# Start-up phase rescheduled: modulation rows, norm sums, first weight loads, and the scale-and-shift of context and latent input

A Trainium2 kernel in Tile, reviewed for correctness before it was run.

## The reference

~~~python
import jax, jax.numpy as jnp
from jax import lax
import numpy as np
D_MODEL = 1024
BATCH = 1
SEQ = 1024
DEPTH = 2
CTX_LEN = 256
GRID_W = 64
N_EVEN = (DEPTH + 1) // 2
N_ODD = DEPTH // 2
RET_HEADS = 4
RET_DK = 128
RET_DV = 128
RET_CHUNK = 128
ATT_HEADS = 4
ATT_KV_HEADS = 2
ATT_HD = 128
Q_BLOCK = 128
ROPE_BASE = 10000.0
CM_WIDTH = 1024
CM_GROUPS = 8
CM_GROUP_DIM = CM_WIDTH // CM_GROUPS
CM_CHUNK = 128
FF_HIDDEN = 4 * D_MODEL
EPS = 1e-6
AB_SIZES = (RET_HEADS * RET_DK, RET_HEADS * RET_DK, RET_HEADS * RET_DV, RET_HEADS * RET_DV,
            ATT_HEADS * ATT_HD, ATT_KV_HEADS * ATT_HD, ATT_KV_HEADS * ATT_HD)
AB_IN_W = sum(AB_SIZES)
AB_OUT_W = RET_HEADS * RET_DV + ATT_HEADS * ATT_HD
kernel_name = 'hybrid_retention_gqa_chunkmlp_dit'
def rms_norm(x, g):
    xf = x.astype(jnp.float32)
    y = xf * lax.rsqrt(jnp.mean(xf * xf, axis=-1, keepdims=True) + EPS)
    return (y * g.astype(jnp.float32)).astype(x.dtype)
def modulate(h, shift, scale):
    return h * (1.0 + scale) + shift
def grid_rope(L, hd):
    rows = L // GRID_W
    row = jnp.repeat(jnp.arange(rows, dtype=jnp.float32), GRID_W)
    col = jnp.tile(jnp.arange(GRID_W, dtype=jnp.float32), rows)
    n_freq = hd // 4
    inv = ROPE_BASE ** (-jnp.arange(n_freq, dtype=jnp.float32) / n_freq)
    ang = jnp.concatenate([row[:, None] * inv[None, :], col[:, None] * inv[None, :]], axis=-1)
    return jnp.cos(ang), jnp.sin(ang)
def apply_rope(x, cos, sin):
    half = x.shape[-1] // 2
    x1, x2 = x[..., :half], x[..., half:]
    cs, sn = cos[None, :, None, :], sin[None, :, None, :]
    out = jnp.concatenate([x1 * cs - x2 * sn, x1 * sn + x2 * cs], axis=-1)
    return out.astype(x.dtype)
def split_heads(t, n, d):
    return t.reshape(t.shape[0], t.shape[1], n, d)
def split_ab(p):
    out, start = [], 0
    for s in AB_SIZES:
        out.append(p[..., start:start + s])
        start += s
    return out
def retention_chunkwise(q, k, v, log_gamma, state0):
    B, L, H, dk = q.shape
    dv = v.shape[-1]
    C = RET_CHUNK
    N = L // C
    qc = q.reshape(B, N, C, H, dk)
    kc = k.reshape(B, N, C, H, dk)
    vc = v.reshape(B, N, C, H, dv)
    pos = jnp.arange(C, dtype=jnp.float32)
    rel = pos[:, None] - pos[None, :]
    decay = jnp.where((rel >= 0)[None], jnp.exp(jnp.maximum(rel, 0.0)[None] * log_gamma[:, None, None]), 0.0)
    scores = jnp.einsum('bnihd,bnjhd->bnhij', qc, kc) * decay
    intra = jnp.einsum('bnhij,bnjhe->bnihe', scores, vc)
    k_decay = jnp.exp((C - 1.0 - pos)[:, None] * log_gamma[None, :])
    q_decay = jnp.exp((pos + 1.0)[:, None] * log_gamma[None, :])
    chunk_decay = jnp.exp(C * log_gamma)[None, :, None, None]
    chunk_kv = jnp.einsum('bnjhd,jh,bnjhe->nbhde', kc, k_decay, vc)
    def step(state, kv_n):
        return chunk_decay * state + kv_n, state
    state_final, state_prev = lax.scan(step, state0, chunk_kv)
    cross = jnp.einsum('bnihd,nbhde->bnihe', qc, state_prev) * q_decay[None, None, :, :, None]
    return (intra + cross).reshape(B, L, H, dv), state_final
def retention_out(o, g):
    B, L, H, dv = o.shape
    of = o.astype(jnp.float32)
    mu = jnp.mean(of, axis=-1, keepdims=True)
    var = jnp.mean(jnp.square(of - mu), axis=-1, keepdims=True)
    y = ((of - mu) * lax.rsqrt(var + EPS)).reshape(B, L, H * dv)
    return y.astype(g.dtype) * jax.nn.silu(g)
def block_attention(q, k, v):
    B, Lq, H, hd = q.shape
    KV = k.shape[2]
    G = H // KV
    nb = Lq // Q_BLOCK
    scale = hd ** -0.5
    qb = q.reshape(B, nb, Q_BLOCK, KV, G, hd).transpose(1, 0, 2, 3, 4, 5)
    def one_block(qi):
        s = jnp.einsum('bqkgd,bskd->bkgqs', qi, k).astype(jnp.float32) * scale
        p = jax.nn.softmax(s, axis=-1)
        return jnp.einsum('bkgqs,bskd->bqkgd', p.astype(v.dtype), v)
    o = lax.map(one_block, qb)
    return o.transpose(1, 0, 2, 3, 4, 5).reshape(B, Lq, H * hd)
def mix_ab(h_lat, h_ctx, w_in, w_out, ret_decay, q_g, k_g):
    B, L, _ = h_lat.shape
    cos_r, sin_r = grid_rope(L, RET_DK)
    cos_a, sin_a = grid_rope(L, ATT_HD)
    lat = split_ab(h_lat @ w_in)
    ctx = split_ab(h_ctx @ w_in)
    flip = lambda t: jnp.flip(t, axis=1)
    rq_l = apply_rope(split_heads(lat[0], RET_HEADS, RET_DK), cos_r, sin_r)
    rk_l = apply_rope(split_heads(lat[1], RET_HEADS, RET_DK), cos_r, sin_r) * (RET_DK ** -0.5)
    rv_l = split_heads(lat[2], RET_HEADS, RET_DV)
    rq_c = split_heads(ctx[0], RET_HEADS, RET_DK)
    rk_c = split_heads(ctx[1], RET_HEADS, RET_DK) * (RET_DK ** -0.5)
    rv_c = split_heads(ctx[2], RET_HEADS, RET_DV)
    log_gamma = jax.nn.log_sigmoid(ret_decay.astype(jnp.float32))
    zero = jnp.zeros((B, RET_HEADS, RET_DK, RET_DV), jnp.float32)
    oc_f, st_f = retention_chunkwise(rq_c, rk_c, rv_c, log_gamma[0], zero)
    ol_f, _ = retention_chunkwise(rq_l, rk_l, rv_l, log_gamma[0], st_f)
    oc_b, st_b = retention_chunkwise(flip(rq_c), flip(rk_c), flip(rv_c), log_gamma[1], zero)
    ol_b, _ = retention_chunkwise(flip(rq_l), flip(rk_l), flip(rv_l), log_gamma[1], st_b)
    ret_l = retention_out(ol_f + flip(ol_b), lat[3])
    ret_c = retention_out(oc_f + flip(oc_b), ctx[3])
    aq_l = apply_rope(rms_norm(split_heads(lat[4], ATT_HEADS, ATT_HD), q_g), cos_a, sin_a)
    ak_l = apply_rope(rms_norm(split_heads(lat[5], ATT_KV_HEADS, ATT_HD), k_g), cos_a, sin_a)
    av_l = split_heads(lat[6], ATT_KV_HEADS, ATT_HD)
    aq_c = rms_norm(split_heads(ctx[4], ATT_HEADS, ATT_HD), q_g)
    ak_c = rms_norm(split_heads(ctx[5], ATT_KV_HEADS, ATT_HD), k_g)
    av_c = split_heads(ctx[6], ATT_KV_HEADS, ATT_HD)
    att_l = block_attention(aq_l, jnp.concatenate([ak_c, ak_l], axis=1), jnp.concatenate([av_c, av_l], axis=1))
    att_c = block_attention(aq_c, ak_c, av_c)
    out_l = jnp.concatenate([ret_l, att_l], axis=-1) @ w_out
    out_c = jnp.concatenate([ret_c, att_c], axis=-1) @ w_out
    return out_l, out_c
def mix_chunk_mlp(h, w_in, v_g, w_s, b_s, w_out):
    B, L, _ = h.shape
    z = jax.nn.gelu(h @ w_in)
    u, v = z[..., :CM_WIDTH], z[..., CM_WIDTH:]
    v = rms_norm(v, v_g)
    vc = v.reshape(B, L // CM_CHUNK, CM_CHUNK, CM_GROUPS, CM_GROUP_DIM)
    sv = jnp.einsum('gpq,bnqgd->bnpgd', w_s, vc) + b_s.T[None, None, :, :, None]
    return (u * sv.reshape(B, L, CM_WIDTH)) @ w_out
def sq_relu_mlp(h, w1, w2):
    return jnp.square(jax.nn.relu(h @ w1)) @ w2
def setup_inputs(seed: int = 0) -> dict:
    key = jax.random.key(seed)
    ks = jax.random.split(key, 24)
    f32 = jnp.float32
    def nrm(k, shape, scale):
        return jax.random.normal(k, shape, f32) * scale
    def gain(k, shape):
        return 1.0 + 0.01 * jax.random.normal(k, shape, f32)
    base = 1.0 - 2.0 ** (-5.0 - jnp.arange(RET_HEADS, dtype=f32))
    logit = jnp.log(base) - jnp.log1p(-base)
    ret_decay = logit[None, None, :] + 0.05 * jax.random.normal(ks[10], (N_EVEN, 2, RET_HEADS), f32)
    return {
        'x': nrm(ks[0], (BATCH, SEQ, D_MODEL), 1.0),
        'c': nrm(ks[1], (BATCH, D_MODEL), 1.0),
        'ctx': nrm(ks[2], (BATCH, CTX_LEN, D_MODEL), 1.0),
        'c_ctx': nrm(ks[3], (D_MODEL,), 1.0),
        'mod_w': nrm(ks[4], (DEPTH, D_MODEL, 6 * D_MODEL), D_MODEL ** -0.5),
        'mod_b': nrm(ks[5], (DEPTH, 6 * D_MODEL), 0.01),
        'norm1_g': gain(ks[6], (DEPTH, D_MODEL)),
        'norm2_g': gain(ks[7], (DEPTH, D_MODEL)),
        'ab_w_in': nrm(ks[8], (N_EVEN, D_MODEL, AB_IN_W), D_MODEL ** -0.5),
        'ab_w_out': nrm(ks[9], (N_EVEN, AB_OUT_W, D_MODEL), AB_OUT_W ** -0.5),
        'ret_decay': ret_decay,
        'att_q_norm_g': gain(ks[11], (N_EVEN, ATT_HD)),
        'att_k_norm_g': gain(ks[12], (N_EVEN, ATT_HD)),
        'cm_w_in': nrm(ks[13], (N_ODD, D_MODEL, 2 * CM_WIDTH), D_MODEL ** -0.5),
        'cm_v_norm_g': gain(ks[14], (N_ODD, CM_WIDTH)),
        'cm_w_s': nrm(ks[15], (N_ODD, CM_GROUPS, CM_CHUNK, CM_CHUNK), CM_CHUNK ** -0.5),
        'cm_b_s': gain(ks[16], (N_ODD, CM_GROUPS, CM_CHUNK)),
        'cm_w_out': nrm(ks[17], (N_ODD, CM_WIDTH, D_MODEL), CM_WIDTH ** -0.5),
        'ff_w1': nrm(ks[18], (DEPTH, D_MODEL, FF_HIDDEN), D_MODEL ** -0.5),
        'ff_w2': nrm(ks[19], (DEPTH, FF_HIDDEN, D_MODEL), FF_HIDDEN ** -0.5),
    }
def reference(x, c, ctx, c_ctx, mod_w, mod_b, norm1_g, norm2_g, ab_w_in, ab_w_out, ret_decay,
              att_q_norm_g, att_k_norm_g, cm_w_in, cm_v_norm_g, cm_w_s, cm_b_s, cm_w_out, ff_w1, ff_w2):
    silu_c = jax.nn.silu(c)
    silu_cc = jax.nn.silu(c_ctx)
    h_stream = ctx
    for l in range(DEPTH):
        last = l == DEPTH - 1
        is_even = l % 2 == 0
        i = l // 2
        mod_lat = (silu_c @ mod_w[l] + mod_b[l])[:, None, :]
        mod_ctx = silu_cc @ mod_w[l] + mod_b[l]
        sh1, sc1, g1, sh2, sc2, g2 = jnp.split(mod_lat, 6, axis=-1)
        csh1, csc1, cg1, csh2, csc2, cg2 = jnp.split(mod_ctx, 6, axis=-1)
        h_lat = modulate(rms_norm(x, norm1_g[l]), sh1, sc1)
        if is_even or not last:
            h_ctx = modulate(rms_norm(h_stream, norm1_g[l]), csh1, csc1)
        if is_even:
            o_lat, o_ctx = mix_ab(h_lat, h_ctx, ab_w_in[i], ab_w_out[i], ret_decay[i],
                                  att_q_norm_g[i], att_k_norm_g[i])
        else:
            o_lat = mix_chunk_mlp(h_lat, cm_w_in[i], cm_v_norm_g[i], cm_w_s[i], cm_b_s[i], cm_w_out[i])
            if not last:
                o_ctx = mix_chunk_mlp(h_ctx, cm_w_in[i], cm_v_norm_g[i], cm_w_s[i], cm_b_s[i], cm_w_out[i])
        x = x + g1 * o_lat
        x = x + g2 * sq_relu_mlp(modulate(rms_norm(x, norm2_g[l]), sh2, sc2), ff_w1[l], ff_w2[l])
        if not last:
            h_stream = h_stream + cg1 * o_ctx
            h_stream = h_stream + cg2 * sq_relu_mlp(modulate(rms_norm(h_stream, norm2_g[l]), csh2, csc2),
                                                     ff_w1[l], ff_w2[l])
    return x
_drawn_inputs = setup_inputs
def setup_inputs(seed=0):
    import zlib
    import numpy as np
    out = dict(_drawn_inputs(seed))
    spreads = {}
    factors = {'norm1_g': 6.837,
     'norm2_g': 5.456,
     'att_q_norm_g': 8.0,
     'att_k_norm_g': 8.0,
     'cm_v_norm_g': 8.0,
     'cm_b_s': 8.0}
    for name, (base, spread) in spreads.items():
        noise = np.random.default_rng([zlib.crc32(name.encode()), seed]).standard_normal(out[name].shape)
        drawn = base * np.exp(spread * noise) if base else spread * noise
        out[name] = __import__('jax').numpy.asarray(drawn.astype(out[name].dtype))
    for name, factor in factors.items():
        out[name] = (out[name] * factor).astype(out[name].dtype)
    return out
~~~

## The kernel before

This version passed the check below.

Parts that the change does not touch are left out, as marked.

~~~python
import math
from contextlib import ExitStack
import numpy as np
import concourse.bass as bass
import concourse.tile as tile
from concourse import mybir
from concourse.masks import make_identity
F32 = mybir.dt.float32
F32R = mybir.dt.float32r
AF = mybir.ActivationFunctionType
ALU = mybir.AluOpType
AX = mybir.AxisListType
P = 128
D = 1024
KT = D // P
T = 1024
NTT = T // P
TC = 256
H = 512
NH = 4
EPS = 1e-6
SCALE = 128.0 ** -0.5
NHID = 32
NW = 12
NPRO = 8
NMW = 6
WCOL = 2 * H
def hybrid_retention_gqa_chunkmlp_kernel(tc, I, out):
    nc = tc.nc
    PSUM = bass.MemoryType.PSUM
    def open_pool(name, bufs=1, **kw):
        st = ExitStack()
        pool = st.enter_context(tc.tile_pool(name=name, bufs=bufs, **kw))
# ... lines 34 to 36 left out
    sring = [stage.tile([P, WCOL], F32, name=f"st{i}") for i in range(3)]
    snext = [0]
    wpool, close_w = open_pool("wpool")
    wring = [wpool.tile([P, WCOL], F32R, name=f"wr{i}") for i in range(NW)]
# ... lines 41 to 44 left out
    def mm_tile(shape, name):
        if banks:
            return banks[0].tile(shape, F32, tag="b", bufs=8, name=name)
        return psum.tile(shape, F32, tag="mm", bufs=2, name=name)
    def aux_tile(shape, name):
        if banks:
            return banks[0].tile(shape, F32, tag="b", bufs=8, name=name)
        return psum.tile(shape, F32, tag="aux", bufs=4, name=name)
# ... lines 53 to 58 left out
    def mm3(ps, a_hi, a_lo, b_hi, b_lo, first, last, more=False):
        nc.tensor.matmul(ps, lhsT=a_hi, rhs=b_hi, start=first, stop=False, skip_group_check=more)
        nc.tensor.matmul(ps, lhsT=a_hi, rhs=b_lo, start=False, stop=False, skip_group_check=more)
        nc.tensor.matmul(ps, lhsT=a_lo, rhs=b_hi, start=False, stop=last, skip_group_check=more)
    def split(src, hi, lo, eng=nc.vector):
        nc.scalar.copy(hi, src)
        eng.tensor_tensor(lo, src, hi.bitcast(F32), ALU.subtract)
    def load_w(src, name, eng=nc.vector):
        st = st_tile()
        nc.sync.dma_start(st, src)
        hi, lo = w_tile(), w_tile()
        split(st, hi, lo, eng)
        return hi, lo
    ident = const.tile([P, P], F32, name="ident")
    make_identity(nc, ident)
    ones = const.tile([P, 1], F32, name="ones")
    nc.vector.memset(ones, 1.0)
    mhalf = const.tile([P, 8], F32, name="mhalf")
    nc.vector.memset(mhalf, -0.5)
    cc = const.tile([P, KT, 2], F32, name="cc")
    nc.sync.dma_start(cc, I["cc"])
    modb = const.tile([P, 2, 48], F32, name="modb")
    nc.sync.dma_start(modb, I["modb"])
    gains = const.tile([P, 5, KT], F32, name="gains")
    nc.sync.dma_start(gains, I["gains"])
    scc = const.tile([P, KT, 2], F32, name="scc")
    nc.scalar.activation(scc, cc, AF.Silu)
    start, close_start = open_pool("start", side="right")
    startx, close_startx = open_pool("startx", side="right")
    ctx_t = start.tile([P, KT, TC], F32, name="ctx_t")
    x_t = [startx.tile([P, T], F32, tag="x0", bufs=8, name=f"x0_{k}") for k in range(KT)]
    nc.sync.dma_start(ctx_t, I["ctxT"].rearrange("(k p) t -> p k t", p=P))
    sh1 = const.tile([P, 2, KT], F32, name="sh1")
    gs1 = const.tile([P, 2, KT], F32, name="gs1")
    def mod_cols(part, dst):
        rsb = start.tile([2, D], F32, tag="rsb", bufs=1, name=f"rsb{part}")
        nc.scalar.copy(rsb, rows[part])
        mcol = aux_tile([P, 8, 2], f"mcol{part}")
        for j in range(8):
            nc.tensor.transpose(mcol[:, j, :], rsb[:, j * P:(j + 1) * P], ident[:2, :2])
        for s in range(2):
            nc.vector.tensor_tensor(dst[:, s, :], mcol[:, :, s], modb[:, 0, part * 8:part * 8 + 8], ALU.add)
            if part == 1:
                nc.vector.scalar_tensor_tensor(dst[:, s, :], dst[:, s, :], 1.0, gains[:, 0, :], ALU.add, ALU.mult)
    mods = {}
    mpool = []
    def mod_steps(todo):
        for l, part in todo:
            acc = mpool[0].tile([P, D], F32, tag="macc", bufs=1, name=f"macc{l}{part}")
            for k in range(KT):
                st = st_tile()
                nc.sync.dma_start(st, I["mod_w"][l, k * P:(k + 1) * P, part * D:(part + 1) * D])
                if k == 0:
                    nc.vector.tensor_scalar(acc, st, scc[:, k, 0:1], None, ALU.mult)
                else:
                    nc.vector.scalar_tensor_tensor(acc, st, scc[:, k, 0:1], acc, ALU.mult, ALU.add)
                yield 1
            col = const.tile([P, KT], F32, name=f"mcol{l}{part}")
            for hf in range(2):
                tp = aux_tile([P, 4, P], f"mtp{l}{part}{hf}")
                for j in range(4):
                    nc.tensor.transpose(tp[:, j, :], acc[:, (hf * 4 + j) * P:(hf * 4 + j + 1) * P], ident)
                nc.vector.tensor_reduce(col[:, hf * 4:hf * 4 + 4], tp, axis=AX.X, op=ALU.add)
            nc.vector.tensor_tensor(col, col, modb[:, l, part * 8:part * 8 + 8], ALU.add)
            if part in (1, 4):
                gi = l * 2 + (part == 4)
                nc.vector.scalar_tensor_tensor(col, col, 1.0, gains[:, gi, :], ALU.add, ALU.mult)
            mods[(l, part)] = col
            yield 1
    modgen = mod_steps([(0, 2), (0, 3), (0, 4), (0, 5)] + [(1, p) for p in range(6)])
    def mod_run(n):
        for _ in range(n):
            if next(modgen, 0) == 0:
                return
    beside = []
    def tick(n=1):
        for _ in range(n):
            for g in list(beside):
                if next(g, 0) == 0:
                    beside.remove(g)
    def drain(*gens):
# ... lines 140 to 144 left out
    def later(g):
        beside.append(g)
        return g
    def norm_acc(pool, ss, src, first, eng=nc.gpsimd):
        if first:
            nc.scalar.activation(ss, src, AF.Square)
            return
        sq = pool.tile([P, H], F32, tag="t", bufs=4, name="sq")
        sq = sq[:, :src.shape[-1]]
        nc.scalar.activation(sq, src, AF.Square)
        eng.tensor_tensor(ss, ss, sq, ALU.add)
    def norm_rstd(pool, ss, w):
        n = w // P
        pc = aux_tile([P, 8], "nsum")
        for t in range(n):
            nc.tensor.matmul(pc[:, t:t + 1], lhsT=ss[:, t * P:(t + 1) * P], rhs=ones, start=True, stop=True)
        ms = pool.tile([P, 8], F32, tag="ms", bufs=2, name="ms")
        nc.vector.tensor_scalar(ms[:, :n], pc[:, :n], 1.0 / D, EPS, ALU.mult, ALU.add)
        rs = pool.tile([P, 8], F32, tag="rs", bufs=2, name="rs")
        nc.gpsimd.tensor_tensor(rs[:, :n], ms[:, :n], mhalf[:, :n], ALU.pow)
        return rs
    def norm_bc(rs, w):
        pb = aux_tile([P, w], "nbc")
        for t in range(w // P):
            nc.tensor.matmul(pb[:, t * P:(t + 1) * P], lhsT=rs[:, t:t + 1].broadcast_to([P, P]), rhs=ident,
                             start=True, stop=True)
        return pb
    hp_pool, close_hp = open_pool("hp")
    hc = [hp_pool.tile([P, 2, 2, TC], F32R, name=f"hc{j}") for j in range(4)]
    hl = [[hp_pool.tile([P, 2, H], F32R, name=f"h0_{hf}_{k}") for k in range(KT)] for hf in range(2)]
    parts = [([ctx_t[:, k, :] for k in range(KT)], TC, 1,
              [(hc[k // 2][:, k % 2, 0, :], hc[k // 2][:, k % 2, 1, :]) for k in range(KT)])]
    for hf in range(2):
        parts.append(([x_t[k][:, hf * H:(hf + 1) * H] for k in range(KT)], H, 0,
                      [(hl[hf][k][:, 0, :], hl[hf][k][:, 1, :]) for k in range(KT)]))
    def p_weight(gi, j):
        return load_w(I["wg"][gi, 2 * j:2 * j + 2].rearrange("k p n -> p k n"), f"g{gi}_{j}",
                      nc.vector if gi else nc.gpsimd)
    def start_sum(srcs, w, i):
        ss = start.tile([P, T], F32, tag="ssx", bufs=1, name=f"ssx{i}")[:, :w]
        for k in range(KT):
            sq = start.tile([P, T], F32, tag="sqx", bufs=2, name="sqx")[:, :w]
            nc.scalar.activation(sq, srcs[k], AF.Square)
            if k == 1:
                nc.vector.tensor_tensor(ss, sq0, sq, ALU.add)
            elif k > 1:
                nc.vector.tensor_tensor(ss, ss, sq, ALU.add)
            sq0 = sq
        return ss
    rows = [mm_tile([2, D], f"modrow{part}") for part in range(2)]
    mws = [start.tile([P, WCOL], F32, name=f"mw{i}") for i in range(NMW)]
    seq = [(part, k) for part in (1, 0) for k in range(KT)]
    def mod_load(i):
        part, k = seq[i]
        nc.sync.dma_start(mws[i % NMW], I["mod_w"][0, k * P:(k + 1) * P, part * D:(part + 1) * D])
    def mod_mm(i):
        part, k = seq[i]
        for j in range(2):
            nc.tensor.matmul(rows[part][:, j * H:(j + 1) * H], lhsT=scc[:, k, :],
                             rhs=mws[i % NMW][:, j * H:(j + 1) * H], start=(k == 0), stop=(k == KT - 1))
    W0 = []
    for i in range(2 * KT):
        if i >= NMW:
            mod_mm(i - NMW)
        if i < KT:
            nc.sync.dma_start(x_t[i], I["xT"][i * P:(i + 1) * P, :])
        mod_load(i)
        if i == 4:
            pbs = [norm_bc(norm_rstd(start, start_sum(parts[0][0], TC, 0), TC), TC)]
        if i in (8, 10, 12, 14):
            W0.append(p_weight(0, len(W0)))
        if i == 8:
            ss_x = start_sum(x_t, T, 1)
        if i == KT + NMW - 1:
            mod_cols(1, gs1)
            rs_x = norm_rstd(start, ss_x, T)
            for hf in range(2):
                pbs.append(norm_bc(rs_x[:, 4 * hf:4 * hf + 4], H))
    for i in range(2 * KT - NMW, 2 * KT):
        mod_mm(i)
    for (srcs, w, s, _), pb in zip(parts, pbs):
        for k in range(KT):
            nc.vector.scalar_tensor_tensor(srcs[k], srcs[k], gs1[:, s, k:k + 1], pb, ALU.mult, ALU.mult)
    mod_cols(0, sh1)
    for i, (srcs, w, s, outs) in enumerate(parts):
        cw = w if i == 2 else TC
        for a in range(0, w, cw):
            for k in range(KT):
                src = srcs[k][:, a:a + cw]
                hi, lo = (o[:, a:a + cw] for o in outs[k])
                shk = sh1[:, s, k:k + 1]
                nc.scalar.activation(hi, src, AF.Identity, bias=shk)
                nc.vector.scalar_tensor_tensor(lo, src, shk, hi.bitcast(F32), ALU.add, ALU.subtract)
    close_startx()
    close_start()
    rz, close_rz = open_pool("rz", side="right")
    rp, close_rp = open_pool("rp", side="right")
    tabs, close_tabs = open_pool("tabs")
    mpool.append(tabs)
    cs2 = tabs.tile([P, NTT, P], F32, name="cs2")
    sn2 = tabs.tile([P, NTT, P], F32, name="sn2")
    nc.sync.dma_start(cs2, I["cs2"])
    nc.sync.dma_start(sn2, I["sn2"])
    qkrow = tabs.tile([P, 384], F32, name="qkrow")
    nc.sync.dma_start(qkrow, I["qkg"].partition_broadcast(P))
    rel = rp.tile([P, 4, P], F32, tag="yT", bufs=1, name="rel")
    nc.sync.dma_start(rel, I["rel"])
    posr = rp.tile([P, 2, P], F32, tag="qfb", bufs=1, name="posr")
    nc.sync.dma_start(posr, I["posr"])
    posc = tabs.tile([P, 2], F32, name="posc")
    nc.sync.dma_start(posc, I["posc"])
    rd = tabs.tile([P, 8], F32, name="rd")
    nc.sync.dma_start(rd, I["rdec"].partition_broadcast(P))
    lg = tabs.tile([P, 8], F32, name="lg")
    ab = tabs.tile([P, 8], F32, name="ab")
    ex = tabs.tile([P, 8], F32, name="ex")
    uu = tabs.tile([P, 8], F32, name="uu")
    u2 = tabs.tile([P, 8], F32, name="u2")
    po = tabs.tile([P, 8], F32, name="po")
    nc.scalar.activation(ab, rd, AF.Abs)
    nc.scalar.activation(ex, ab, AF.Exp, scale=-1.0)
    nc.vector.tensor_scalar(uu, ex, 2.0, None, ALU.add)
    nc.vector.reciprocal(uu, uu)
    nc.vector.tensor_tensor(uu, uu, ex, ALU.mult)
    nc.vector.tensor_tensor(u2, uu, uu, ALU.mult)
    nc.vector.tensor_scalar(po, u2, 2.0 / 17.0, 2.0 / 15.0, ALU.mult, ALU.add)
# ... lines 271 to 274 left out
    nc.vector.tensor_scalar(lg, rd, 0.0, None, ALU.min)
    nc.vector.tensor_tensor(lg, lg, po, ALU.subtract)
    cdec = tabs.tile([P, 8], F32, name="cdec")
    nc.scalar.activation(cdec, lg, AF.Exp, scale=128.0)
    kdec = tabs.tile([P, 8], F32, name="kdec")
    dmat = [tabs.tile([P, P], F32, name=f"dmat{h}") for h in range(NH)]
    qdec = [tabs.tile([P, 2, P], F32, name=f"qdec{h}") for h in range(NH)]
    for h in range(NH):
        for d in range(2):
# ... lines 284 to 286 left out
            e = rp.tile([P, P], F32, tag=("sd", "y")[d], bufs=1, name=f"rele{d}{h}")
            nc.scalar.activation(e, rel[:, d, :], AF.Exp, scale=lg[:, j:j + 1])
            nc.vector.tensor_tensor(e, e, rel[:, 2 + d, :], ALU.mult)
            if d == 0:
                nc.vector.tensor_scalar(dmat[h], e, SCALE, None, ALU.mult)
            else:
                nc.vector.scalar_tensor_tensor(dmat[h], e, SCALE, dmat[h], ALU.mult, ALU.add)
    nc.vector.tensor_scalar(kdec, kdec, SCALE, None, ALU.mult)
    aq_d = dram.tile([4, P, T], F32, name="aq_d")
    ak_d = dram.tile([2, P, TC + T], F32, name="ak_d")
    av_d = dram.tile([2, P, 10, P], F32, name="av_d")
    yr_d = dram.tile([4, P, T], F32, name="yr_d")
    xp_d = dram.tile([KT, P, T], F32, name="xp_d")
    def p_group(gi, c0, ctx_evac, lat_evac):
        W = [p_weight(gi, j) for j in range(4)] if gi else W0
        def wap(k, hl_, a, b):
            return W[k // 2][hl_][:, (k % 2) * H + a:(k % 2) * H + b]
        def ctx_mm():
            ps = mm_tile([P, 2, H], f"pc{gi}")
            for t in range(2):
                for k in range(KT):
# ... lines 308 to 311 left out
            return ps
        at = {0: 0, 5: 4}.get(gi, 2)
        for tp in range(4):
            if tp == at:
                ctx_evac(ctx_mm())
                tick()
            ps = mm_tile([P, 2, H], f"pl{gi}_{tp}")
            for t in range(2):
                tt = tp * 2 + t
                hf, o = tt // 4, (tt % 4) * P
                for k in range(KT):
                    mm3(ps[:, t, :], hl[hf][k][:, 0, o:o + P], hl[hf][k][:, 1, o:o + P],
                        wap(k, 0, 0, H), wap(k, 1, 0, H), k == 0, k == KT - 1)
                if gi:
                    mod_run(3)
                tick()
# ... lines 328 to 334 left out
    def rope(srcv, tp, n):
        cst = cs2[:, 2 * tp:2 * tp + 2, :]
        snt = sn2[:, 2 * tp:2 * tp + 2, :]
        ta = rz.tile([P, 2, 3, P], F32, tag="ropea", bufs=1, name="ropea")[:, :, :n, :]
        tb = rz.tile([P, 2, 3, P], F32, tag="ropeb", bufs=1, name="ropeb")[:, :, :n, :]
# ... lines 340 to 346 left out
    def ztile(shape, name):
        return rz.tile(shape, F32, tag="z", bufs=7, name=name)
    def rms_heads(z, a, n, row):
        sq = rz.tile([P, 2, 3, P], F32, tag="ropea", bufs=1, name="hsq")[:, :, :n, :]
        zv = head_view(z, a, n)
        nc.scalar.activation(sq, zv, AF.Square)
        ms = rp.tile([P, 8], F32, tag="hms", bufs=2, name="hms")
        nc.vector.tensor_reduce(ms[:, :2 * n].rearrange("p (t h) -> p t h", t=2), sq, axis=AX.X, op=ALU.add)
        nc.vector.tensor_scalar(ms[:, :2 * n], ms[:, :2 * n], 1.0 / P, EPS, ALU.mult, ALU.add)
        rs = rp.tile([P, 8], F32, tag="hrs", bufs=2, name="hrs")
        nc.gpsimd.tensor_tensor(rs[:, :2 * n], ms[:, :2 * n], mhalf[:, :2 * n], ALU.pow)
        rsb_ = rs[:, :2 * n].rearrange("p (t h) -> p t h", t=2).unsqueeze(3).broadcast_to([P, 2, n, P])
        nc.vector.tensor_tensor(zv, zv, rsb_, ALU.mult)
        zf = z[:, :, a:a + n * P]
        nc.vector.tensor_tensor(zf, zf, row.unsqueeze(1).broadcast_to([P, 2, n * P]), ALU.mult)
    def a_group(G):
        def ctx_evac(ps):
# ... lines 364 to 368 left out
        def ctx_out(z):
            yield 1
            tp_ = aux_tile([P, 2, P], f"tac{G}")
            for t in range(2):
                nc.tensor.transpose(tp_[:, t, :], z[:, t, 0:P], ident)
            o = rp.tile([P, 2, P], F32, tag="qkT", bufs=1, name=f"oac{G}")
            nc.scalar.copy(o, tp_)
            nc.sync.dma_start(ak_d[G, :, 0:TC], o.rearrange("p t d -> p (t d)"))
            yield 1
        def lat_evac(tp, ps):
            z = ztile([P, 2, H], f"zal{G}_{tp}")
# ... lines 380 to 386 left out
        def lat_out(tp, z):
            yield 1
            o = rp.tile([P, 3, 2, P], F32, tag="qkT", bufs=1, name=f"oal{G}_{tp}")
            for t in range(2):
# ... lines 391 to 396 left out
            nc.sync.dma_start(ak_d[G, :, TC + tp * TC:TC + (tp + 1) * TC], o[:, 2].rearrange("p t d -> p (t d)"))
            yield 1
        p_group(4 + G, TC, ctx_evac, lat_evac)
    def r_group(h):
        Z = [None] * 4
        S = [rp.tile([P, NTT, P], F32, tag=f"S{d}", bufs=1, name=f"S{d}_{h}") for d in range(2)]
# ... lines 403 to 408 left out
        def ctx_state(z):
            vcs = rp.tile([P, 2, 2, P], F32, tag="vk", bufs=1, name=f"vc_{h}")
            for d in range(2):
                nc.scalar.activation(vcs[:, d], z[:, :, P:2 * P], AF.Copy, scale=kd[d])
            yield 1
            for d in range(2):
                vc = vcs[:, d]
                kv = aux_tile([P, 2, P], f"kvc{d}_{h}")
                for t in range(2):
                    nc.tensor.matmul(kv[:, t, :], lhsT=z[:, t, 0:P], rhs=vc[:, t, :], start=True, stop=True)
                dst = S[d][:, 0 if d == 0 else NTT - 1, :]
                nc.scalar.copy(dst, kv[:, d, :])
                nc.vector.scalar_tensor_tensor(dst, dst, cd[d], kv[:, 1 - d, :], ALU.mult, ALU.add)
            yield 1
        def lat_evac(tp, ps):
            z = ztile([P, 2, H], f"zrl{h}_{tp}")
# ... lines 425 to 432 left out
        def heads():
            for d in range(2):
                vk = rp.tile([P, NTT, P], F32, tag="vk", bufs=1, name=f"vk{d}_{h}")
                for tp in range(4):
                    nc.scalar.activation(vk[:, 2 * tp:2 * tp + 2, :], Z[tp][:, :, TC:TC + P], AF.Copy, scale=kd[d])
                yield 1
                order = list(range(NTT - 1)) if d == 0 else list(range(NTT - 1, 0, -1))
                for b in range(2):
                    part = order[b * 4:b * 4 + 4]
                    kv = aux_tile([P, 4, P], f"kv{d}_{h}_{b}")
                    for j, n in enumerate(part):
                        nc.tensor.matmul(kv[:, j, :], lhsT=zc(n, P), rhs=vk[:, n, :], start=True, stop=True)
                    for j, n in enumerate(part):
                        m = n + 1 if d == 0 else n - 1
                        nc.vector.scalar_tensor_tensor(S[d][:, m, :], S[d][:, n, :], cd[d], kv[:, j, :],
                                                       ALU.mult, ALU.add)
            for hf in range(2):
                ns = [hf * 4 + j for j in range(4)]
                pq = aux_tile([P, 4, P], f"pq{h}_{hf}")
                for j, n in enumerate(ns):
                    nc.tensor.transpose(pq[:, j, :], zc(n, 0), ident)
                qk = rp.tile([P, 2, 4, P], F32, tag="qkT", bufs=1, name=f"qk{h}_{hf}")
                nc.scalar.copy(qk[:, 0], pq)
                qfb = rp.tile([P, 2, 4, P], F32, tag="qfb", bufs=1, name=f"qfb{h}_{hf}")
                for d in range(2):
                    nc.vector.tensor_tensor(qfb[:, d], pq, qdec[h][:, d, :].unsqueeze(1).broadcast_to([P, 4, P]), ALU.mult)
                pk = aux_tile([P, 4, P], f"pk{h}_{hf}")
                for j, n in enumerate(ns):
                    nc.tensor.transpose(pk[:, j, :], zc(n, P), ident)
                nc.scalar.copy(qk[:, 1], pk)
                yield 1
                sT = aux_tile([P, 4, P], f"sT{h}_{hf}")
                for j in range(4):
                    nc.tensor.matmul(sT[:, j, :], lhsT=qk[:, 1, j, :], rhs=qk[:, 0, j, :], start=True, stop=True)
                sd = rp.tile([P, 4, P], F32, tag="sd", bufs=1, name=f"sd{h}_{hf}")
                nc.vector.tensor_tensor(sd, sT, dmat[h].unsqueeze(1).broadcast_to([P, 4, P]), ALU.mult)
                yield 1
                po_ = aux_tile([P, 4, P], f"po{h}_{hf}")
                for j, n in enumerate(ns):
                    nc.tensor.matmul(po_[:, j, :], lhsT=sd[:, j, :], rhs=zc(n, TC), start=True, stop=False)
                    nc.tensor.matmul(po_[:, j, :], lhsT=qfb[:, 0, j, :], rhs=S[0][:, n, :], start=False, stop=False)
                    nc.tensor.matmul(po_[:, j, :], lhsT=qfb[:, 1, j, :], rhs=S[1][:, n, :], start=False, stop=True)
                mv = rp.tile([P, 4, 2], F32, tag="mv", bufs=2, name="mv")
                for j in range(4):
                    bs = rp.tile([P, 6], F32, tag="bs", bufs=2, name="bs")
                    nc.vector.bn_stats(bs, po_[:, j, :])
                    nc.vector.bn_aggr(mv[:, j, :], bs)
                rs = rp.tile([P, 4], F32, tag="grs", bufs=2, name="grs")
                nc.vector.tensor_scalar(rs, mv[:, :, 1], EPS, None, ALU.add)
                nc.gpsimd.tensor_tensor(rs, rs, mhalf[:, :4], ALU.pow)
                y = rp.tile([P, 4, P], F32, tag="y", bufs=1, name=f"y{h}_{hf}")
                for j, n in enumerate(ns):
                    nc.vector.scalar_tensor_tensor(y[:, j, :], po_[:, j, :], mv[:, j, 0:1], zc(n, TC + P),
                                                   ALU.subtract, ALU.mult)
                nc.vector.tensor_tensor(y, y, rs.unsqueeze(2).broadcast_to([P, 4, P]), ALU.mult)
                yield 1
                py = aux_tile([P, 4, P], f"py{h}_{hf}")
                for j in range(4):
                    nc.tensor.transpose(py[:, j, :], y[:, j, :], ident)
                yT = rp.tile([P, H], F32, tag="yT", bufs=1, name=f"yT{h}_{hf}")
                nc.scalar.copy(yT, py.rearrange("p a b -> p (a b)"))
                nc.sync.dma_start(yr_d[h, :, hf * H:(hf + 1) * H], yT)
                yield 1
        later(heads())
    for h in range(NH):
# ... lines 498 to 504 left out
    sring.append(nt.tile([P, WCOL], F32, name="st3"))
    yf_pool, close_yf = open_pool("yf")
    yf = [yf_pool.tile([P, T], F32, name=f"yf{k}") for k in range(KT)]
# ... lines 508 to 512 left out
    def att_load(G, hh):
        if hh == 0:
            akl = load_w(ak_d[G, :, TC:], f"ak{G}")
            akc = w_tile()[:, :2 * TC].rearrange("p (a b) -> p a b", a=2)
            av = ap_.tile([P, 2, 10 * P], F32R, tag="av", bufs=2, name=f"av{G}")
            avd = av_d[G].rearrange("p n d -> p (n d)")
            for dst, src in ((akc, ak_d[G, :, 0:TC]), (av[:, :, 0:1024], avd[:, 0:1024]), (av[:, :, 1024:], avd[:, 1024:])):
                st = st_tile()[:, :src.shape[-1]]
                nc.sync.dma_start(st, src)
                split(st, dst[:, 0], dst[:, 1])
            kv_t[G] = (akl, akc, av)
        aq_t[2 * G + hh] = load_w(aq_d[2 * G + hh], f"aq{2 * G + hh}")
    def scores(head, qt):
# ... lines 526 to 533 left out
        mx = ap_.tile([P, 4], F32, tag="mx", bufs=3, name="mx")
# ... lines 535 to 537 left out
        pr = ap_.tile([P, 10, P], F32, tag="pr", bufs=3, name="pr")
        sm = ap_.tile([P, 4], F32, tag="sm", bufs=3, name="sm")
        prf = pr.rearrange("p a b -> p (a b)")
        nc.scalar.activation(prf[:, 0:TC], s2, AF.Exp, scale=SCALE, bias=mx[:, 2:3], accum_out=sm[:, 1:2])
        nc.scalar.activation(prf[:, TC:], s1, AF.Exp, scale=SCALE, bias=mx[:, 2:3], accum_out=sm[:, 0:1])
        nc.vector.tensor_tensor(sm[:, 2:3], sm[:, 0:1], sm[:, 1:2], ALU.add)
        nc.vector.reciprocal(sm[:, 3:4], sm[:, 2:3])
        if qt % 2 == 0:
            nc.vector.tensor_scalar(prf, prf, sm[:, 3:4], None, ALU.mult)
        else:
            nc.scalar.activation(prf, prf, AF.Copy, scale=sm[:, 3:4])
        pr_t[(head, qt)] = pr
    def turn(head, qt):
        if qt % 2 == 0:
            pt_t[(head, qt // 2)] = pt_pool.tile([P, 2, 10, TC], F32R, tag="pt", bufs=2, name=f"pt{head}_{qt}")
# ... lines 553 to 590 left out
    bank_pool, close_banks = open_pool("banks", space=PSUM, reuse_waits="tile")
    banks.append(bank_pool)
    def gemm_fm(ps, W, src, hf):
        for k in range(KT):
            mm3(ps, W[0][:, k * P:(k + 1) * P], W[1][:, k * P:(k + 1) * P],
                src[hf][k][:, 0, :], src[hf][k][:, 1, :], k == 0, k == KT - 1)
    FORMS = ("B11", "T2", "B21", "T3", "T1", "T4", "B22")
    fpool, close_f = open_pool("fpool", side="right", reuse_waits="tile")
    def f_tile(name, dtype=F32R):
        return fpool.tile([P, 2, H], dtype, tag="f", bufs=28, name=name)
    def tmp(name):
        return nt.tile([P, H], F32, tag="t", bufs=4, name=name)
# ... lines 603 to 607 left out
    def w_form(src, name, keep=False):
        w = src.shape[-1]
        t = f_tile(name) if keep else w_tile().rearrange("p (a b) -> p a b", a=2)
        split(src, t[:, 0, :w], t[:, 1, :w])
        return t
    def w_raw(*srcs):
        n = sum(src.shape[-2] for src in srcs)
        r = st_tile()[:, :2 * n * P]
        r = r.rearrange("p (j w) -> p j w", j=2)
        rn = r.rearrange("p j (n c) -> p j n c", c=P)
        o = 0
        for src in srcs:
            nc.sync.dma_start(rn[:, :, o:o + src.shape[-2]], src)
            o += src.shape[-2]
        return r
    def w_forms(src, name, skip=False, keep=False):
# ... lines 624 to 632 left out
        s2 = tmp(f"s2_{name}")[:, :w]
        nc.vector.tensor_tensor(s2, s1, R1[:, 0], ALU.subtract)
        f["S2"] = w_form(s2, f"w2_{name}")
        f["S1"] = w_form(s1, f"w3_{name}", keep)
        nc.vector.tensor_tensor(R2[:, 0], R1[:, 0], R2[:, 0], ALU.subtract)
        f["S3"] = w_form(R2[:, 0], f"w4_{name}")
        nc.vector.tensor_tensor(R1[:, 1], R1[:, 1], s2, ALU.subtract)
        f["S4"] = w_form(R1[:, 1], f"w5_{name}", keep)
        f["A22"] = w_form(R2[:, 1], f"w6_{name}")
        return f
    def norm_tmp(l, i):
        return [nt.tile([P, H], F32, tag="ss", bufs=2, name=f"ss{l}{i}{hf}") for hf in range(2)]
    def out_proj(l, yh, wo, xsrc, xt, x1_d, F):
        ss = norm_tmp(l, 0)
        for hf in range(2):
            sl = slice(hf * H, (hf + 1) * H)
            for m in range(KT):
                W = load_w(wo[m].rearrange("p k j -> p (k j)"), f"wo{l}_{hf}_{m}")
# ... lines 651 to 656 left out
                nc.sync.dma_start(x1_d[m, :, sl], xt[m][:, sl])
                norm_acc(nt, ss[hf], xt[m][:, sl], m == 0, nc.vector)
                tick()
            drain()
            later(norm_forms(l, hf, ss[hf], xt, F))
    def norm_forms(l, hf, ss, xt, F):
        sl = slice(hf * H, (hf + 1) * H)
        rs = norm_rstd(nt, ss, H)
        yield 1
        pb = norm_bc(rs, H)
        gs, sh = mods[(l, 4)], mods[(l, 3)]
        for t in range(4):
            for j in range(2):
                k = 2 * t + j
                x = xt[k][:, sl]
                nc.vector.scalar_tensor_tensor(x, x, gs[:, k:k + 1], pb, ALU.mult, ALU.mult)
                nc.scalar.activation(x, x, AF.Identity, bias=sh[:, k:k + 1])
            def form(n, src, eng=nc.vector):
                o = f_tile(f"{n}_{l}_{t}")
                F.setdefault(n, []).append(o)
                split(src, o[:, 0, :], o[:, 1, :], eng)
            if hf == 0:
                form("B11", xt[2 * t][:, sl])
                form("B21", xt[2 * t + 1][:, sl])
            else:
                b11, b21 = xt[2 * t][:, 0:H], xt[2 * t + 1][:, 0:H]
                b12, b22 = xt[2 * t][:, H:], xt[2 * t + 1][:, H:]
                t1, t2 = tmp(f"t1_{l}{t}"), tmp(f"t2_{l}{t}")
                nc.vector.tensor_tensor(t1, b12, b11, ALU.subtract)
                nc.vector.tensor_tensor(t2, b22, t1, ALU.subtract)
                form("T2", t2)
                nc.vector.tensor_tensor(b12, b22, b12, ALU.subtract)
                form("T3", b12)
                form("T1", t1)
                nc.vector.tensor_tensor(b21, b21, t2, ALU.subtract)
                form("T4", b21)
                form("B22", b22)
            yield 1
    def mlp_up(l, F, s_d, utemp, pro):
        def src(p):
            return lambda i: [I["w1"][l, p, i]]
        for p in [NPRO] + list(range(NPRO)) + list(range(NPRO + 1, 16)):
            f = w_forms(src(p), f"u{l}_{p}", skip=p in pro)
            a, b, e = (mm_tile([P, H], f"u{n}{l}_{p}") for n in "abe")
            def act(t):
                nc.scalar.activation(t, t, AF.Relu)
                nc.scalar.activation(t, t, AF.Square)
            def put(n, t):
                nc.sync.dma_start(s_d[p][FORMS.index(n)], t)
            early = p in pro
            e1, s11 = utemp(f"e1_{l}_{p}"), utemp(f"s11_{l}_{p}")
            if early:
                nc.sync.dma_start(e1, pro[p])
                nc.sync.dma_start(s11, s_d[p][0])
            else:
                block(b, f["A11"], F["B11"], True)
                nc.scalar.copy(e1, b)
# ... lines 714 to 719 left out
            if early:
                nc.vector.tensor_tensor(u2, b, e1, ALU.add)
            else:
                nc.scalar.copy(u2, b)
            block(e, f["S1"], F["T1"], True)
            u3 = utemp(f"u3_{l}_{p}")
            if early:
                nc.vector.tensor_tensor(u3, e, e1, ALU.add)
            else:
                nc.scalar.copy(u3, e)
            block(b, f["S3"], F["T3"], False)
# ... lines 731 to 736 left out
            t1, t2 = utemp(f"q1_{l}_{p}"), utemp(f"q2_{l}_{p}")
            nc.vector.tensor_tensor(t1, u2, s11, ALU.subtract)
            put("T1", t1)
            nc.vector.tensor_tensor(t2, u3, t1, ALU.subtract)
            put("T2", t2)
            nc.vector.tensor_tensor(u2, u3, u2, ALU.subtract)
            put("T3", u2)
            block(b, f["A22"], F["T4"], False)
            if early:
                nc.vector.tensor_tensor(e1, b, e1, ALU.add)
                act(e1)
            else:
                nc.scalar.activation(e1, b, AF.Relu)
                nc.scalar.activation(e1, e1, AF.Square)
            put("B21", e1)
            t4 = utemp(f"q4_{l}_{p}")
            nc.vector.tensor_tensor(t4, e1, t2, ALU.subtract)
            put("T4", t4)
    def up_first(l, F, s_d, e_d):
        for p0 in range(0, NPRO, 4):
            ps = [mm_tile([P, H], f"uf{l}_{p0 + d}") for d in range(4)]
            W = []
            for d in range(4):
                R = w_raw(I["w1"][l, p0 + d, 0])
                W.append([w_form(R[:, j], f"wf{l}_{p0 + d}_{j}") for j in range(2)])
            for d in range(4):
                block(ps[d], W[d][0], F["B11"], True)
# ... lines 764 to 767 left out
            for d in range(4):
# ... lines 769 to 771 left out
                nc.scalar.activation(s11, ps[d], AF.Relu)
                nc.scalar.activation(s11, s11, AF.Square)
                nc.sync.dma_start(s_d[p0 + d][0], s11)
    def mlp_down(l, xt, s_d, x1_d, done):
        S = {}
        loaded = set()
        def load_s(p):
            S[p] = {}
            for i, n in enumerate(FORMS):
                o = f_tile(f"s{n}_{l}_{p}")
                lo = o[:, 1, :]
                nc.sync.dma_start(lo.bitcast(F32), s_d[p][i])
                split(lo.bitcast(F32), o[:, 0, :], lo)
                S[p][n] = o
        def stt(o, ps_, g):
            nc.vector.scalar_tensor_tensor(o, ps_, g, o, ALU.mult, ALU.add)
        def job(*parts, keep=False):
            for p in range(max(p1 for _, _, p1 in parts)):
                if p >= min(p0 for _, p0, _ in parts) and p not in S:
                    load_s(p)
            for q, _, _ in parts:
                for m in (q, q + 4):
                    if m not in loaded:
                        nc.sync.dma_start(xt[m], x1_d[m])
                        loaded.add(m)
            name = f"d{l}_{parts[0][0]}_{parts[0][1]}"
            f = w_forms(lambda i: [I["w2"][l, q, i, :, :, p0:p1] for q, p0, p1 in parts], name, keep=keep)
            todo = [[] for _ in range(9)]
            o = 0
            for q, p0, p1 in parts:
                F = {n: [S[p][n] for p in range(p0, p1)] for n in FORMS}
# ... lines 803 to 834 left out
    def layer_mlp(l, F, close_xt, s_d, e_d, x1_d, done):
# ... lines 836 to 839 left out
        ring = [up.tile([P, H], F32, name=f"ur{l}_{i}") for i in range(16)]
# ... lines 841 to 844 left out
        xt = {m: xd.tile([P, T], F32, name=f"xd{l}_{m}") for m in (1, 5, 2, 6, 3, 7, 0, 4)}
        left = mlp_down(l, xt, s_d, x1_d, lambda q, hf: done(q, hf, xt))
        return close_xd, xt, left
    def scratch(l):
        s_d = [dram.tile([7, P, H], F32, name=f"s_d{l}_{p}") for p in range(16)]
        e_d = [dram.tile([P, H], F32, name=f"e_d{l}_{p}") for p in range(NPRO)]
        x1_d = dram.tile([KT, P, T], F32, name=f"x1_d{l}")
# ... lines 852 to 858 left out
    xt = [xa.tile([P, T], F32, name=f"xa{m}") for m in range(KT)]
    s_d, e_d, x1_d = scratch(0)
    F = {}
# ... lines 862 to 914 left out
    wsT = gp.tile([P, 8, P], F32, name="wsT")
    nc.sync.dma_start(wsT, I["wsT"])
    bsb = gp.tile([P, 8, P], F32, name="bsb")
    nc.sync.dma_start(bsb, I["bs"].partition_broadcast(P))
    vs = gp.tile([P, 8, NTT], F32, name="vs")
    for cg in range(2):
        W = v_weights(1) if cg else wv0
# ... lines 922 to 931 left out
    vt = gp.tile([P, NTT], F32, name="vt")
    nc.vector.tensor_reduce(vt, vs.rearrange("p g t -> p t g"), axis=AX.X, op=ALU.add)
    nc.vector.tensor_scalar(vt, vt, 1.0 / D, EPS, ALU.mult, ALU.add)
    vr = gp.tile([P, NTT], F32, name="vr")
    nc.gpsimd.tensor_tensor(vr, vt, mhalf, ALU.pow)
    yg = [[None] * 8 for _ in range(2)]
    def gate(g, hf, u):
# ... lines 939 to 945 left out
        if hf == 0 and g < 4:
            y = za.tile([P, 2, H], F32R, name=f"yg{g}_{hf}")
# ... lines 948 to 952 left out
    for g in range(8):
        W = load_w(I["wu"][g].rearrange("p k j -> p (k j)"), f"wu{g}")
        nc.vector.tensor_tensor(zg[g], zg[g], vr.unsqueeze(2).broadcast_to([P, NTT, P]), ALU.mult)
        for hf in range(2):
# ... lines 957 to 959 left out
            nc.scalar.activation(u, ps, AF.Gelu_apprx_tanh)
            waits.append((g, hf, u))
            if len(waits) > 1:
                gate(*waits.pop(0))
# ... lines 964 to 967 left out
    for m in range(KT):
        if m < 4:
            xt.append(f_tile(f"xb{m}", F32).rearrange("p a b -> p (a b)"))
        else:
            xt.append(xq.tile([P, T], F32, name=f"xb{m}"))
    s_d, e_d, x1_d = scratch(1)
    F = {}
# ... lines 975 to 993 left out
def lay_out(x, c, ctx, c_ctx, mod_w, mod_b, norm1_g, norm2_g, ab_w_in, ab_w_out, ret_decay,
# ... lines 995 to 1001 left out
    A = {}
# ... lines 1003 to 1036 left out
def kernel(**inputs):
    import concourse.bacc as _bacc
    from concourse.bass_utils import run_bass_kernel_spmd as _run
    A = lay_out(**{k: np.asarray(v) for k, v in inputs.items()})
    nc = _bacc.Bacc("TRN2", target_bir_lowering=False, num_devices=1, dynamic_dma_scratch_size=1024)
    I = {k: nc.dram_tensor(f"in_{k}", a.shape, mybir.dt.from_np(a.dtype), kind="ExternalInput").ap()
         for k, a in A.items()}
    out = nc.dram_tensor("out_0", (D, T), F32, kind="ExternalOutput").ap()
# ... lines 1045 to 1049 left out
~~~

## The change

The change reorders the kernel's opening so that the DMA stream, the modulation matmuls, the norm sums and the scale/shift work overlap better. One string of steps interleaves modulation-weight loads, latent loads and first-group weight loads. The norm sums become generators, the latent one advancing as each input tile is loaded, and the modulation row copy is separated from its transposes. The context is scaled as soon as its gain is known, and the latent input is scaled and shifted in pieces so that the first projection group can start earlier; the arithmetic stays the same.

~~~diff
--- before.py
+++ after.py
@@ -89,11 +89,13 @@
     x_t = [startx.tile([P, T], F32, tag="x0", bufs=8, name=f"x0_{k}") for k in range(KT)]
     nc.sync.dma_start(ctx_t, I["ctxT"].rearrange("(k p) t -> p k t", p=P))
     sh1 = const.tile([P, 2, KT], F32, name="sh1")
     gs1 = const.tile([P, 2, KT], F32, name="gs1")
-    def mod_cols(part, dst):
+    def mod_row(part):
         rsb = start.tile([2, D], F32, tag="rsb", bufs=1, name=f"rsb{part}")
         nc.scalar.copy(rsb, rows[part])
+        return rsb
+    def mod_cols(part, rsb, dst):
         mcol = aux_tile([P, 8, 2], f"mcol{part}")
         for j in range(8):
             nc.tensor.transpose(mcol[:, j, :], rsb[:, j * P:(j + 1) * P], ident[:2, :2])
         for s in range(2):
@@ -178,20 +180,19 @@
         parts.append(([x_t[k][:, hf * H:(hf + 1) * H] for k in range(KT)], H, 0,
                       [(hl[hf][k][:, 0, :], hl[hf][k][:, 1, :]) for k in range(KT)]))
     def p_weight(gi, j):
         return load_w(I["wg"][gi, 2 * j:2 * j + 2].rearrange("k p n -> p k n"), f"g{gi}_{j}",
-                      nc.vector if gi else nc.gpsimd)
+                      nc.vector)
     def start_sum(srcs, w, i):
-        ss = start.tile([P, T], F32, tag="ssx", bufs=1, name=f"ssx{i}")[:, :w]
+        ss = start.tile([P, w], F32, tag=f"ssx{i}", bufs=1, name=f"ssx{i}")
         for k in range(KT):
-            sq = start.tile([P, T], F32, tag="sqx", bufs=2, name="sqx")[:, :w]
-            nc.scalar.activation(sq, srcs[k], AF.Square)
-            if k == 1:
-                nc.vector.tensor_tensor(ss, sq0, sq, ALU.add)
-            elif k > 1:
+            if k == 0:
+                nc.scalar.activation(ss, srcs[k], AF.Square)
+            else:
+                sq = start.tile([P, T], F32, tag="sqx", bufs=2, name="sqx")[:, :w]
+                nc.scalar.activation(sq, srcs[k], AF.Square)
                 nc.vector.tensor_tensor(ss, ss, sq, ALU.add)
-            sq0 = sq
-        return ss
+            yield ss
     rows = [mm_tile([2, D], f"modrow{part}") for part in range(2)]
     mws = [start.tile([P, WCOL], F32, name=f"mw{i}") for i in range(NMW)]
     seq = [(part, k) for part in (1, 0) for k in range(KT)]
     def mod_load(i):
@@ -201,41 +202,66 @@
         part, k = seq[i]
         for j in range(2):
             nc.tensor.matmul(rows[part][:, j * H:(j + 1) * H], lhsT=scc[:, k, :],
                              rhs=mws[i % NMW][:, j * H:(j + 1) * H], start=(k == 0), stop=(k == KT - 1))
+    def scaled(i, k, a, w):
+        srcs, _, s, _ = parts[i]
+        x = srcs[k][:, a:a + w]
+        nc.vector.scalar_tensor_tensor(x, x, gs1[:, s, k:k + 1], pbs[i][:, a:a + w], ALU.mult, ALU.mult)
+    def shifted(i, k, a, w):
+        srcs, _, s, outs = parts[i]
+        src = srcs[k][:, a:a + w]
+        hi, lo = (o[:, a:a + w] for o in outs[k])
+        shk = sh1[:, s, k:k + 1]
+        nc.scalar.activation(hi, src, AF.Identity, bias=shk)
+        nc.vector.scalar_tensor_tensor(lo, src, shk, hi.bitcast(F32), ALU.add, ALU.subtract)
     W0 = []
-    for i in range(2 * KT):
-        if i >= NMW:
-            mod_mm(i - NMW)
-        if i < KT:
-            nc.sync.dma_start(x_t[i], I["xT"][i * P:(i + 1) * P, :])
-        mod_load(i)
-        if i == 4:
-            pbs = [norm_bc(norm_rstd(start, start_sum(parts[0][0], TC, 0), TC), TC)]
-        if i in (8, 10, 12, 14):
+    pbs = []
+    nm = nx = 0
+    sum_x = start_sum(x_t, T, 1)
+    sum_c = start_sum(parts[0][0], TC, 0)
+    for what in "mmxmmxxmmxmmxmmxxwmmxwmmwmmw":
+        if what == "m":
+            if nm >= NMW:
+                mod_mm(nm - NMW)
+            mod_load(nm)
+            nm += 1
+            if nm == 4:
+                ss_c = [ss for ss in sum_c][-1]
+            if nm == NMW + 2:
+                rs_c = norm_rstd(start, ss_c, TC)
+            if nm == NMW + 4:
+                pbs.append(norm_bc(rs_c, TC))
+            if nm == NMW + KT:
+                row = mod_row(1)
+            if nm == NMW + KT + 2:
+                mod_cols(1, row, gs1)
+                for k in range(KT):
+                    scaled(0, k, 0, TC)
+        elif what == "x":
+            nc.sync.dma_start(x_t[nx], I["xT"][nx * P:(nx + 1) * P, :])
+            nx += 1
+            ss_x = next(sum_x)
+        else:
             W0.append(p_weight(0, len(W0)))
-        if i == 8:
-            ss_x = start_sum(x_t, T, 1)
-        if i == KT + NMW - 1:
-            mod_cols(1, gs1)
-            rs_x = norm_rstd(start, ss_x, T)
-            for hf in range(2):
-                pbs.append(norm_bc(rs_x[:, 4 * hf:4 * hf + 4], H))
-    for i in range(2 * KT - NMW, 2 * KT):
+    for i in range(2 * KT - NMW, 2 * KT - 2):
         mod_mm(i)
-    for (srcs, w, s, _), pb in zip(parts, pbs):
+    rs_x = norm_rstd(start, ss_x, T)
+    for i in range(2 * KT - 2, 2 * KT):
+        mod_mm(i)
+    row = mod_row(0)
+    for hf in range(2):
+        pbs.append(norm_bc(rs_x[:, 4 * hf:4 * hf + 4], H))
+    for k in range(4):
+        scaled(1, k, 0, TC)
+    mod_cols(0, row, sh1)
+    for k in range(KT):
+        shifted(0, k, 0, TC)
+    for i, a, w in ((1, 0, TC), (1, TC, TC), (2, 0, H)):
         for k in range(KT):
-            nc.vector.scalar_tensor_tensor(srcs[k], srcs[k], gs1[:, s, k:k + 1], pb, ALU.mult, ALU.mult)
-    mod_cols(0, sh1)
-    for i, (srcs, w, s, outs) in enumerate(parts):
-        cw = w if i == 2 else TC
-        for a in range(0, w, cw):
-            for k in range(KT):
-                src = srcs[k][:, a:a + cw]
-                hi, lo = (o[:, a:a + cw] for o in outs[k])
-                shk = sh1[:, s, k:k + 1]
-                nc.scalar.activation(hi, src, AF.Identity, bias=shk)
-                nc.vector.scalar_tensor_tensor(lo, src, shk, hi.bitcast(F32), ALU.add, ALU.subtract)
+            if a or i == 2 or k >= 4:
+                scaled(i, k, a, w)
+            shifted(i, k, a, w)
     close_startx()
     close_start()
     rz, close_rz = open_pool("rz", side="right")
     rp, close_rp = open_pool("rp", side="right")
~~~

## The check

The check is the build for the chip, then a run in the instruction-level simulator with its race detector on. The run must end, and the outputs must be finite and agree with the reference within bounds. The ways it can end:

A. it passes
B. a data race: two accesses to the same memory (SBUF, PSUM or DRAM) that nothing orders, a PSUM bank conflict among them
C. a semaphore race: a wait that different increments can meet, or an increment or clear that is not ordered with a wait and can change what the wait sees
D. deadlock or hang: instructions wait on each other for ever, whether the build finds the cycle, the simulator stops, or the run times out
E. NaN or inf turns up in an output or on the way
F. wrong values: finite, but they differ from the reference by more than the check allows
G. a read of memory that was never written or still holds another tile's data, or an access out of bounds
H. the build refuses the kernel: no space, an operand or instruction that the hardware rules do not allow, or a check of the builder such as low-precision accumulation
I. the chip stops the program with an error

## The review, before the run

**Step counts.** The string `"mmxmmxxmmxmmxmmxxwmmxwmmwmmw"` holds 16 `m`, 8 `x` and 4 `w`. These match `2 * KT` loads, eight latent tiles and four W0 weights. Milestones 4, 8, 10, 14 and 16 are all reached. The loop issues `mod_mm(0..9)` and the tail issues 10..13 and then 14, 15, so each runs once.

**Modulation ring (6 slots).** `mod_mm(nm - NMW)` precedes `mod_load(nm)`, which overwrites the same `mws` tile, so Tile orders the write after the read. At nm = 14, `mod_mm(7)` has just closed the part 1 row, so `mod_row(1)` copies a complete sum. `mod_row(0)` follows `mod_mm(15)`.

**`rsb`, bufs=1.** `rsb1` is read by the transposes at nm = 16, and `rsb0` is first written after the loop. The two lifetimes do not cross.

**Generators.** Eight calls of `next(sum_x)` run k = 0..7, each after its own `x_t` load. The last add is traced before the eighth yield, so `ss_x` is complete. `sum_c` is exhausted by the list comprehension at nm = 4. Square straight into `ss` at k = 0 initialises it, and the order of addition is unchanged. The separate tags `ssx0` and `ssx1` are needed because both sums are now live together. `sqx` has two slots, each freed by an add that waits on nothing later.

**PSUM aux, 4 slots.** The order is ctx nsum, ctx nbc, mcol1, x nsum, x nbc0, x nbc1, mcol0.
- When x nbc0 is first written, the ctx nsum slot has been released by earlier code.
- x nbc1 can take the ctx nbc slot, whose last reader `scaled(0, ...)` is traced at nm = 16.
- mcol0 can take mcol1's slot.
- No tile that has to take a used slot needs a later tile to release it.

The two `rows` tiles hold the two `mm` slots, two banks each, so PSUM is exactly eight banks.

**Open accumulation groups.** Norm matmuls and transposes now run while a modulation row is still accumulating. The Trainium skill's PSUM page limits the clearing by a first matmul to its own bank and written quadrants. These outputs use aux banks, while `rows` use mm banks. `mod_mm` already kept two groups open in two banks.

**Coverage of scale and shift.**
- Context: `scaled(0)` for all k, then `shifted(0)`.
- Half 0, columns 0:256: k < 4 is scaled early and k >= 4 by the loop condition.
- Half 0, columns 256:512: `a` is nonzero, so all k are scaled.
- Half 1: `i == 2`, so all k are scaled.

Every region is scaled once and then shifted once. In-place scaling of `x_t` comes after all Squares, because `rs_x` depends on the finished sum. `pbs` is filled in the order ctx, half 0, half 1. `gs1` and `sh1` are written before use, with the same `s` index as before.

**Queues.** The fourth weight DMA reuses the first stage tile and waits for its split. That split depends only on earlier loads, so no cycle forms through the sync queue.

**Engine change.** W0's `lo` subtraction moves from GpSimd to Vector. It is the same fp32 subtraction that the other groups already use there.

**Least trusted: SBUF space.** In KiB per partition:
- start before: ctx 8, rsb 4, ssx 4, sqx 8, mws 24 = 48
- startx 32, stage 12, wring 48, hp 80

That totals 220 KiB. The visible const tiles add about 1.7 KiB and the small norm tiles 0.125 KiB, assuming 32-byte padding. The Trainium skill's SBUF page gives 224 KiB active. Reading `dynamic_dma_scratch_size=1024` as a per-partition figure leaves 223 KiB. The old layout had about 1.2 KiB spare, and the new `[P, TC]` sum takes 1 KiB, leaving roughly 200 bytes. It fits unless omitted lines add const tiles.

Chances: A 87%, B 1%, C 1%, D 2%, E 1%, F 1%, G 1%, H 6%, I 0%.

Forecast: A

## The result

The version passed the check. It also gave the right result on a Trainium2 chip.

## An earlier try

An earlier version of this change deadlocked:

~~~text
DeadlockException: Deadlock detected!
Tile sqx_161 (needed by I-162, InstActivation from kernel.py::189) is waiting for a slot of tag 'sqx' (without tag= or offset=, a tile's tag is its name) of pool 'start' (bufs=2); all of that tag's slots are held by sqx_154, sqx_159.
Tile rsb0_312 (needed by I-313, InstTensorCopy from kernel.py::95) is waiting for a slot of tag 'rsb' of pool 'start' (bufs=1); all of that tag's slots are held by rsb1_252.
If the tiles on a line above must be live at the same time, raise bufs= for their tag or give some of them another tag.
  line 1072, in kernel: with tile.TileContext(nc) as tc:
~~~

From that version to this one:

~~~diff
--- before.py
+++ after.py
@@ -179,25 +179,24 @@
     for hf in range(2):
         parts.append(([x_t[k][:, hf * H:(hf + 1) * H] for k in range(KT)], H, 0,
                       [(hl[hf][k][:, 0, :], hl[hf][k][:, 1, :]) for k in range(KT)]))
     def p_weight(gi, j):
         return load_w(I["wg"][gi, 2 * j:2 * j + 2].rearrange("k p n -> p k n"), f"g{gi}_{j}",
                       nc.vector)
     def start_sum(srcs, w, i):
         ss = start.tile([P, w], F32, tag=f"ssx{i}", bufs=1, name=f"ssx{i}")
         for k in range(KT):
-            sq = start.tile([P, T], F32, tag="sqx", bufs=2, name="sqx")[:, :w]
-            nc.scalar.activation(sq, srcs[k], AF.Square)
-            if k == 1:
-                nc.vector.tensor_tensor(ss, sq0, sq, ALU.add)
-            elif k > 1:
+            if k == 0:
+                nc.scalar.activation(ss, srcs[k], AF.Square)
+            else:
+                sq = start.tile([P, T], F32, tag="sqx", bufs=2, name="sqx")[:, :w]
+                nc.scalar.activation(sq, srcs[k], AF.Square)
                 nc.vector.tensor_tensor(ss, ss, sq, ALU.add)
-            sq0 = sq
             yield ss
     rows = [mm_tile([2, D], f"modrow{part}") for part in range(2)]
     mws = [start.tile([P, WCOL], F32, name=f"mw{i}") for i in range(NMW)]
     seq = [(part, k) for part in (1, 0) for k in range(KT)]
     def mod_load(i):
         part, k = seq[i]
         nc.sync.dma_start(mws[i % NMW], I["mod_w"][0, k * P:(k + 1) * P, part * D:(part + 1) * D])
     def mod_mm(i):
         part, k = seq[i]
~~~

## Why

**Squares under tag `sqx`, two slots.** The earlier try settles this one. It differs from the passing version only inside `start_sum`, and it deadlocked.

In that version the k = 0 square sat in an `sqx` tile until the k = 1 add, `tensor_tensor(ss, sq0, sq, ALU.add)`. The step string starts `mmxmm`. The code order of first writes under the tag is therefore:
- latent k = 0, at the first `x`
- context k = 0, at nm = 4
- context k = 1, also at nm = 4, and after it context k = 2 to 7
- latent k = 1, at the next `x`

The tool numbers fit if tiles and instructions share one counter. sqx_154 and its Square take 154 and 155, and two `mod_load` DMAs take 156 and 157. The context `ss` tile takes 158, sqx_159 and its Square take 159 and 160, and then come sqx_161 and I-162.

So sqx_161 is the context k = 1 square, and both holders precede it. It waits for a slot. sqx_159 is released only by the add that reads sqx_161. sqx_154 is released only by the add with the latent k = 1 square, which comes later under the same tag. Neither can happen.

The report's `rsb` line reads as a consequence, by inference. rsb1_252 is first written before rsb0_312 and is released by the transposes into `mcol1`. `mcol1` follows the context norm tiles under `aux`, and those wait for the blocked context sum.

The passing version writes `nc.scalar.activation(ss, srcs[k], AF.Square)` at k = 0. Every `sqx` tile is now released by `tensor_tensor(ss, ss, sq, ALU.add)` in its own step, whose inputs are all earlier. Paused between yields, a generator holds no unpaired square. By the same reasoning a third slot would also break the cycle, but it costs 4 KiB, more than the review's space estimate leaves (not run).

**The two sums.** `tag=f"ssx{i}"` lets both live together. With one shared tag and one slot, the latent sum would hold it from the first `x` until its norm matmul. That matmul's `aux` tile follows the context one, which needs the context sum: another cycle (not run).

**Row copy.** At nm = 14 the trip has just issued `mod_mm(7)`, the last of part 1, before `mod_row(1)`. One trip earlier, `mod_mm(7)` would not have been issued, and the sum would be short of its last term (not run). `mod_row(0)` follows `mod_mm(15)`. `rsb0` reuses the single slot after `mod_cols(1, row, gs1)`.

**PSUM.** The `aux` order is context sum, context broadcast, `mcol1`, latent sum, two latent broadcasts, `mcol0`. Each of the last three can take a slot whose readers are already traced. The `aux` tiles written during an open `rows` group use other banks. The Trainium skill's page "PSUM — Partial Sum Buffer" limits what a group's first matmul clears to its own bank and quadrants.

**Scale and shift coverage.** The first four `scaled(1, k, 0, TC)` calls pair with `if a or i == 2 or k >= 4`. Every region is scaled once and then shifted. Dropping `i == 2` would leave half 1 unscaled for k < 4 (not run).

**Not settled.** The runs print no SBUF total, so the margin is only an estimate. No run isolates the row copy, the `ssx` tags or the move of the W0 subtraction to Vector.

## On a chip

A simulator pass leaves open real engine timing. A PSUM bank conflict is not left out: the check counts it among its data races. The reported Trainium2 run gave the right result, so nothing shown remains open for that run; how often it was repeated is not shown.

## The review in hindsight

The forecast was right. The step that decided it was: "`sqx` has two slots, each freed by an add that waits on nothing later." Together with the note that Square straight into `ss` at k = 0 initialises it, that closes the place where the earlier try deadlocked.

That step is right but thinly argued. The review gave this place a single line and did not list who holds the two slots at nm = 4, when the latent generator is paused and the context sum runs through. It also did not say that the k = 0 form is what makes two slots enough; it treated that form as a matter of initialisation and addition order.

It named SBUF space as least trusted and gave the build refusal 6% against 2% for a deadlock. The space estimate was reasonable, and the build accepted the layout. The earlier try shows that the slots of `sqx` were a spot where this change did fail once.

## What to carry to other kernels

When a loop that ran in one go becomes a generator interleaved with another, list for each shared tag which tiles are held while one generator is paused. A tile kept from one step to the next occupies a slot through everything that runs between, so a slot count that served uninterrupted loops can deadlock. Writing the first term straight into the accumulator removes that held tile without using more slots; the accumulator itself stays held across the pauses, so its tag needs the same listing. In a deadlock report, look for the line whose holders wait on the waiter itself, directly or through the order of the tag; other lines may only follow from it.
